# A change to a kernel

A Trainium2 kernel in Tile for eight cores. Each change is traced through the code before it is run; then its result is given, and at the end why.

## The inputs

From the reference program:

~~~python
D_MODEL = 2048
BATCH = 1
SEQ = 512
DEPTH = 1
HEAD_DIM = 128
D_MIX = D_MODEL
D_CONV = D_MIX // 4
D_FOX = (3 * D_MIX) // 8
D_NSA = D_MIX - D_CONV - D_FOX
H_FOX = D_FOX // HEAD_DIM
H_NSA = D_NSA // HEAD_DIM
NSA_KV_HEADS = 2
NSA_GROUP = H_NSA // NSA_KV_HEADS
NSA_KV_DIM = NSA_KV_HEADS * HEAD_DIM
CONV_WIDTH = 3
Q_BLOCK = 128
CMP_LEN = 32
CMP_STRIDE = 16
CMP_HIDDEN = 256
SEL_LEN = 64
SEL_TOPK = 16
WINDOW = 512
REL_BUCKETS = 32
REL_MAX_DIST = 128
NORM_EPS = 1e-6
NEG_BIG = -1e30
FORCED_SCORE = 1e4
N_IN = 4 * D_CONV + 4 * D_FOX + H_FOX + 2 * D_NSA + 6 * NSA_KV_DIM + 3 * H_NSA
kernel_name = "hybrid_conv_fox_nsa_trunk"
_drawn_inputs = setup_float32
def setup_float32(seed: int = 0) -> dict:
    key = jax.random.key(0)
    ks = jax.random.split(key, 18)
    f32 = jnp.float32
    def nrm(k, shape, sc):
        return jax.random.normal(k, shape, f32) * sc
    flat_cmp = CMP_LEN * HEAD_DIM
    return {
        'x': nrm(ks[0], (BATCH, SEQ, D_MODEL), 1.0),
        'c': nrm(ks[1], (BATCH, D_MODEL), 1.0),
        'w_ada': nrm(ks[2], (DEPTH, D_MODEL, 3 * D_MODEL), 0.5 * D_MODEL ** -0.5),
        'b_ada': nrm(ks[3], (DEPTH, 3 * D_MODEL), 0.02),
        'pre_norm': 1.0 + nrm(ks[4], (DEPTH, D_MODEL), 0.05),
        'post_norm': 1.0 + nrm(ks[5], (DEPTH, D_MODEL), 0.05),
        'w_in': nrm(ks[6], (DEPTH, D_MODEL, N_IN), D_MODEL ** -0.5),
        'b_forget': jax.random.uniform(ks[7], (DEPTH, H_FOX), f32, 1.0, 4.0),
        'conv_w': nrm(ks[8], (DEPTH, CONV_WIDTH, D_CONV), CONV_WIDTH ** -0.5),
        'cmp_pe_k': nrm(ks[9], (DEPTH, CMP_LEN, HEAD_DIM), 0.5),
        'cmp_w1_k': nrm(ks[10], (DEPTH, flat_cmp, CMP_HIDDEN), flat_cmp ** -0.5),
        'cmp_w2_k': nrm(ks[11], (DEPTH, CMP_HIDDEN, HEAD_DIM), 2.0 * CMP_HIDDEN ** -0.5),
        'cmp_pe_v': nrm(ks[12], (DEPTH, CMP_LEN, HEAD_DIM), 0.5),
        'cmp_w1_v': nrm(ks[13], (DEPTH, flat_cmp, CMP_HIDDEN), flat_cmp ** -0.5),
        'cmp_w2_v': nrm(ks[14], (DEPTH, CMP_HIDDEN, HEAD_DIM), 2.0 * CMP_HIDDEN ** -0.5),
        'w_out': nrm(ks[15], (DEPTH, D_MIX, D_MODEL), D_MIX ** -0.5),
        'rel_bias': nrm(ks[16], (REL_BUCKETS, H_NSA), 0.5),
    }
def setup_float32(seed=0):
    import zlib
    import numpy as np
    out = dict(_drawn_inputs(seed))
    spreads = {}
    factors = {'post_norm': 3.658, 'cmp_pe_k': 3.112}
    for name, (base, spread) in spreads.items():
        noise = np.random.default_rng([zlib.crc32(name.encode()), seed]).standard_normal(out[name].shape)
        drawn = base * np.exp(spread * noise) if base else spread * noise
        out[name] = __import__('jax').numpy.asarray(drawn.astype(out[name].dtype))
    for name, factor in factors.items():
        out[name] = (out[name] * factor).astype(out[name].dtype)
    return out
def setup_inputs():
    return {k: jnp.asarray(v).astype(jnp.bfloat16) for k, v in setup_float32(0).items()}
~~~

## The kernel

This version passes the check below. Parts that the changes do not touch are left out, as marked.

~~~python
import math
import numpy as np
import concourse.bass as bass
from concourse import mybir
from concourse.kernels.custom_comms.operand import DstId, remote_transfer
from concourse.libnrt import PhysicalAddress, get_dma_mask_from_physical, logical_to_physical_core_id
F32 = mybir.dt.float32
BF = mybir.dt.bfloat16
AF = mybir.ActivationFunctionType
OP = mybir.AluOpType
AX = mybir.AxisListType
GROUP = [list(range(8))]
NEG = -1.0e30
SCALE = 128 ** -0.5
def input_shard_spec():
    c8 = ("core_a", "core_b", "hbm")
    return {
        "x": (None, c8, None),
        "c": (None, c8),
        "w_ada": (None, c8, None),
        "w_out": (None, None, c8),
        "cmp_w1_k": (None, None, ("core_b", "hbm")),
        "cmp_w1_v": (None, None, ("core_b", "hbm")),
    }
def _bucket(n):
    n = np.maximum(n, 0)
    nf = np.maximum(n, 16).astype(np.float32)
    large = 16 + (np.log(nf / np.float32(16)).astype(np.float32) / np.float32(math.log(8.0))
                  * np.float32(16)).astype(np.int32)
    return np.where(n < 16, n, np.minimum(large, 31))
def _tables():
# ... lines 32 to 38 left out
    rev = np.eye(32)[::-1]
    def put(blocks):
        t = np.zeros((128, 128))
        for src, dst in blocks:
            t[32 * src:32 * src + 32, 32 * dst:32 * dst + 32] = rev
        return t
# ... lines 45 to 56 left out
    cy = put([(0, 0), (1, 1)])
    tabs = np.concatenate([t0, t1, t2, t3, ty0, ty5, cx, cy], axis=1)
    isv = np.array([[0, 0, 0], [0, 0, 0], [1, 1, 1], [1, 1, 1],
                    [0, 0, 0], [0, 0, 0], [1, 1, 0], [0, 1, 1]], np.float32)
    rows = np.arange(64)
    percore = np.zeros((8, 128, 7), np.float32)
    for r in range(8):
        q = np.where(rows < 32, 32 * r + rows, 256 + 32 * r + rows - 32)
        percore[r, 0:64, 3] = q >= 31
    percore[:, :, 0:3] = isv[:, None, :]
    percore[:, :, 4:7] = 1.0 - isv[:, None, :]
    return onehot.astype(bf), np.eye(128).astype(bf), tabs.astype(bf), percore
def kernel(tc, ins, outs):
    nc = tc.nc
    out = outs[0]
    x = ins["x"][0]
    w_in = ins["w_in"][0]
    w_ada = ins["w_ada"][0]
    onehot_d, ident_d, tabs_d, percore_d = [nc.inline_tensor(t, name=f"tab{i}") for i, t in enumerate(_tables())]
    def after(inst, other):
        tc.add_manual_dep(inst.ins, other.ins.name,
                          mybir.DependencyInfo(mybir.DependencyClass.Sync, mybir.DependencyReason.DATA),
                          reason="dma order")
        return inst
# ... lines 81 to 85 left out
    ):
        def ct(shape, dt, name, tag=None):
            return cp.tile(shape, dt, name=name, tag=tag or name)
        def mm(shape, dt, name):
            return pp.tile(shape, dt, name=name, tag="mm", bufs=3)
        def ps(shape, dt, name):
            return pp.tile(shape, dt, name=name, tag="s", bufs=3)
        def pt(shape, dt, name):
            return pp.tile(shape, dt, name=name, tag="pt", bufs=2)
# ... lines 95 to 102 left out
        qz = ct([128, 8, 192], BF, "qz")
        cv = ct([128, 8, 136], BF, "cv")
        yall = [ct([128, 16, 8, 32], BF, f"yall{i}") for i in range(2)]
        ssall = [ct([128, 9, 2], F32, f"ssall{i}") for i in range(2)]
        fin = [ct([128, 2, 8, 256], BF, f"fin{i}") for i in range(2)]
        dests = [modall, gateall, xr, xnT, wfg, kvall, fall, hidall, qz, cv, *yall, *ssall, *fin]
        w_v = w_in.rearrange("(k p) c -> p k c", p=128)
        wada_v = w_ada.rearrange("(k p) c -> p k c", p=128)
        with tc.collective(replica_groups=GROUP, shared_outs=[d[:] for d in dests], sems=28) as cc:
            sems = iter(cc.sems)
            def send(dst, src, pat, rearr=False):
                s = next(sems)
                kw = {"rearrange": pat} if rearr else {"repeat": pat}
                inc = cc.remote_dma_broadcast_einops(dst, src, remote_sem=s, **kw)
                cc.wait_inc(s, inc, acquire=[dst])
            xo = ct([64, 2048], BF, "xo")
            nc.sync.dma_start(out=xo[:], in_=x[:, :])
# ... lines 120 to 139 left out
            def load_kv(q):
                k0, k1 = cuts[q], cuts[q + 1]
                return nc.sync.dma_start(out=wkv[:, k0:k1, :], in_=w_v[:, k0:k1, bass.ds(off_kv, 384)])
# ... lines 143 to 150 left out
            def small_loads():
                nc.scalar.dma_start(out=small[0:48, :], in_=ins["b_ada"][0].rearrange("(r p) -> r p", p=128))
                nc.scalar.dma_start(out=small[48:64, :], in_=ins["pre_norm"][0].rearrange("(r p) -> r p", p=128))
                nc.scalar.dma_start(out=small[64:76, :], in_=ins["conv_w"][0].rearrange("j (k p) -> (j k) p", p=128))
                nc.scalar.dma_start(out=rel[0:32, 0:6], in_=ins["rel_bias"][:, :])
# ... lines 156 to 172 left out
            def ada_mm(t0, t1):
                for t in range(t0, t1):
                    for k in range(2):
                        nc.tensor.matmul(pmod[:, t:t + 1], wada[:, k, t * 128:(t + 1) * 128], cT[:, k:k + 1],
                                         start=t == 0 and k == 0, stop=k == 1, skip_group_check=True)
            pwarm = mm([128, 512], F32, "pwarm")
            def spin(n):
                for _ in range(n):
                    nc.tensor.matmul(pwarm[:], ident[:], wada[:, 0, 0:512], start=True, stop=True)
# ... lines 182 to 191 left out
            def send_x(q):
                k0, k1 = cuts[q], cuts[q + 1]
                send(xnT[:, k0:k1], xoT[:, k0:k1], "R p t f -> S p t R f")
# ... lines 195 to 215 left out
                pv = ps([7, 400], F32, "pv")
                nc.tensor.matmul(pv[:], rel[:], onehot[:, hf * 400:(hf + 1) * 400], start=True, stop=True)
                nc.scalar.copy(vb[:, hf * 400:(hf + 1) * 400], pv[:])
            vd = nc.dram_tensor("vd", [7, 800], BF)
# ... lines 220 to 222 left out
            wr = w_in.rearrange("(r j p) c -> r p j c", r=8, p=128)
            nc.sync.dma_start(out=wfgo[:, :, 0:6], in_=wr[bass.ds(pid, 1), :, :, 4352:4358].rearrange("o p j c -> (o p) j c"))
            nc.sync.dma_start(out=wfgo[:, :, 6:24], in_=wr[bass.ds(pid, 1), :, :, 7430:7448].rearrange("o p j c -> (o p) j c"))
            nc.sync.dma_start(out=vd[:, :], in_=vb[:])
            percore = ct([128, 7], F32, "percore")
            nc.sync.dma_start(out=percore[:], in_=percore_d[bass.ds(pid, 1), :, :].rearrange("o p c -> (o p) c"))
            wqz = ct([128, 16, 384], BF, "wqz")
            off_qz = pid * 384 + 2048 + ((pid + 2) // 4) * 1542 + ((pid + 2) // 8) * 12
            for q in range(2):
                nc.sync.dma_start(out=wqz[:, 8 * q:8 * q + 8, :], in_=w_v[:, 8 * q:8 * q + 8, bass.ds(off_qz, 384)])
            FX = ct([128, 768], BF, "FX")
            bx = ct([128, 2, 512], BF, "bx")
# ... lines 235 to 257 left out
            nc.gpsimd.memset(cvs[:, 0, :, 0, 0:2], 0.0)
            nc.gpsimd.memset(FX[0:96, :], 0.0)
            zero6 = ct([6, 512], F32, "zero6")
            nc.gpsimd.memset(zero6[:], 0.0)
            G = ct([128, 2, 5], F32, "G")
            nc.gpsimd.memset(G[:], 1.0)
            for i in range(2):
                nc.gpsimd.memset(ssall[i][:, 8], 1e-6)
            Gc = ct([128, 2, 2], F32, "Gc")
            nc.gpsimd.memset(Gc[:], 0.0)
            kcv = ct([128, 3, 512], BF, "kcv")
            nc.gpsimd.memset(kcv[:, 2, 32:512], 0.0)
            identf = ct([128, 128], F32, "identf")
            nc.gpsimd.tensor_copy(identf[:], ident[:])
            hT = xnT[:].rearrange("p k r f -> p k (r f)")
            kvs = ct([128, 3, 512], BF, "kvs", "t4")
            pk = [mm([128, 512], F32, f"pk{t}") for t in range(3)]
            def kv_mm(k, t):
                nc.tensor.matmul(pk[t][:], wkv[:, k, t * 128:(t + 1) * 128], hT[:, k], start=k == 0, stop=k == 15)
            for k in range(16):
                shift, scale = ash[:, k:k + 1], ash[:, 16 + k:17 + k]
# ... lines 279 to 296 left out
            kts = [wp.tile([128, 512], BF, name="kt", tag="kt", bufs=3) for _ in range(3)]
# ... lines 298 to 319 left out
            def kv_form(t):
                pn_ = pt([128, 512], BF, "pnat")
                for b in range(4):
                    nc.tensor.transpose(pn_[:, b * 128:(b + 1) * 128], kts[t][:, b * 128:(b + 1) * 128], ident[:])
                nc.vector.tensor_scalar(kts[t][:], kts[t][:], percore[:, 4 + t:5 + t], None, OP.mult)
                return nc.vector.scalar_tensor_tensor(kvs[:, t], pn_[:], percore[:, t:t + 1], kts[t][:], OP.mult, OP.add)
            def kv_send(t):
                send(kvall[:, :, t], kvs[:, t], "R p f -> S p R f")
            def qz_mm(pq, t, ks):
                for k in ks:
                    nc.tensor.matmul(pq[:], wqz[:, k, t * 128:(t + 1) * 128], hT[:, k], start=k == 0, stop=k == 15)
            def qz_evac(pq, t):
                v = pq[:].rearrange("p (a s f) -> p s a f", a=2, s=8)
                nc.scalar.copy(qzs[:, 0:4, t], v[:, 0:4])
                return nc.vector.tensor_copy(qzs[:, 4:8, t], v[:, 4:8])
            xc = ct([128, 4, 256], BF, "xc")
            pn = ct([128, 256], BF, "pn")
            wadag = ct([128, 2, 2048], BF, "wadag", "t5")
            pq = ps([128, 512], F32, "pq")
            qz_mm(pq, 0, range(0, 2))
# ... lines 340 to 386 left out
            for i in range(2):
                nc.scalar.copy(xc[64 * i:64 * i + 64], xr[:].rearrange("p (b i) f -> p i b f", i=2)[:, i])
            send(qz[:], qzs[:].rearrange("p s t a f -> p s (t a f)"), "R p S f -> S p R f", rearr=True)
            qzv = qz[:].rearrange("p r (t f) -> p (r t) f", t=3)
            after(nc.sync.dma_start(out=w1[:], in_=ins["cmp_w1_k"][0].rearrange("(l d) h -> d l h", d=128), cond=pid < 4), qz_i)
            nc.sync.dma_start(out=w1[:], in_=ins["cmp_w1_v"][0].rearrange("(l d) h -> d l h", d=128), cond=pid >= 4)
            nc.sync.dma_start(out=wadag[:], in_=wada_v[:, :, 4096:6144])
            nc.sync.dma_start(out=pn[:], in_=ins["post_norm"][:, bass.ds(pid * 256, 256)].to_broadcast([128, 256]))
            def conv_steps():
                for t in range(2):
                    pc = mm([128, 512], F32, "pc")
                    for k in range(16):
                        nc.tensor.matmul(pc[:], wcv[:, k, t * 128:(t + 1) * 128], hT[:, k], start=k == 0, stop=k == 15)
                        if k < 15:
                            yield
                    pcv = pc[:].rearrange("p (a s f) -> p a s f", a=2, s=8)
                    pcs = pc[:].rearrange("p (a s f) -> p s a f", a=2, s=8)
                    nc.scalar.copy(cvs[:, 0:4, t, :, 2:34], pcs[:, 0:4])
                    nc.vector.tensor_copy(cvs[:, 4:8, t, :, 2:34], pcs[:, 4:8])
                    nc.vector.tensor_copy(cvs[:, 1:8, t, 0, 0:2], pcv[:, 0, 0:7, 30:32])
                    nc.vector.tensor_copy(cvs[:, 1:8, t, 1, 0:2], pcv[:, 1, 0:7, 30:32])
                    nc.vector.tensor_copy(cvs[:, 0, t, 1, 0:2], pcv[:, 0, 7, 30:32])
                    yield
                send(cv[:], cvs[:].rearrange("p s t a f -> p s (t a f)"), "R p S f -> S p R f", rearr=True)
            conv_gen = conv_steps()
            def fill(gen, n):
                for _ in range(n):
                    next(gen, None)
            cvv = cv[:].rearrange("p r (t a f) -> p (r t) a f", t=2, a=2)
            qs = ct([128, 12, 64], BF, "qs")
            nc.vector.tensor_scalar(qs[:, 0:6], qzv[:, 0:6], SCALE, None, OP.mult)
            nc.vector.tensor_scalar(qs[:, 6:12], qzv[:, 12:18], SCALE, None, OP.mult)
            zt = ct([128, 12, 64], BF, "zt")
            sz = ct([128, 12, 64], BF, "sz")
            def z_silu(i):
                zin = qzv[:, 6 + 12 * i:12 + 12 * i]
                nc.scalar.activation(zt[:, 6 * i:6 * i + 6], zin, AF.Tanh, scale=0.5)
                nc.gpsimd.tensor_scalar(zt[:, 6 * i:6 * i + 6], zt[:, 6 * i:6 * i + 6], 0.5, 0.5, OP.mult, OP.add)
                nc.gpsimd.tensor_tensor(sz[:, 6 * i:6 * i + 6], zt[:, 6 * i:6 * i + 6], zin, OP.mult)
# ... lines 426 to 431 left out
            def fx(a, w):
                return FX[:, 512:512 + w] if a == 0 else FX[:, 0:w]
            def stage_scores(n):
                a, i = seq[n]
                w = 256 if a == 0 else 512
                us = units[4 * i:4 * i + 4]
                R = 32 * len(us)
                S = st[n]["S"] = ps([128, w], F32, "S")
                first = [[(0, fx(a, w))], [(1, fx(a, w)), (4, by[:, a, 0:w])], [(2, bx[:, a, 0:w])], [(3, bx[:, a, 0:w])], [(5, by[:, a, 0:w])]][i]
                for m, (tb, mv) in enumerate(first):
                    kk = 64 if tb >= 4 else 128
                    nc.tensor.matmul(S[0:R], tabs[0:kk, tb, 0:R], mv, start=m == 0, stop=False, skip_group_check=True)
                for j, (kind, h, br) in enumerate(us):
                    q, k = (qs[:, h], kv[:, h]) if kind == "f" else (qs[:, 6 + h], kv[:, 16 + 4 * br + h // 3])
                    nc.tensor.matmul(S[32 * j:32 * j + 32, :], q[:, 32 * a:32 * a + 32], k[:, 0:w], start=False, stop=True,
                                     tile_position=(0, 32 * j), skip_group_check=True)
            def rows_of(n):
                return 64 if seq[n][1] == 4 else 128
            def stage_max(n):
                R = rows_of(n)
                nm = st[n]["nm"] = wp.tile([128, 1], F32, name="nm", tag="nm", bufs=4)
                nc.vector.tensor_reduce(nm[0:R], st[n]["S"][0:R], AX.X, OP.max, negate=True)
            def stage_exp(n):
                a, i = seq[n]
                R = rows_of(n)
                w = 256 if a == 0 else 512
                P = st[n]["P"] = wp.tile([128, 512], BF, name="P", tag="P", bufs=3)
                sm = st[n]["sm"] = wp.tile([128, 1], F32, name="sm", tag="sm", bufs=4)
                nc.scalar.activation(P[0:R, 0:w], st[n]["S"][0:R], AF.Exp, bias=st[n]["nm"][0:R], accum_out=sm[0:R])
            def stage_norm(n):
                a, i = seq[n]
                R = rows_of(n)
                w = 256 if a == 0 else 512
                rc = wp.tile([128, 1], F32, name="rc", tag="rc", bufs=4)
                nc.vector.reciprocal(rc[0:R], st[n]["sm"][0:R])
                P = st[n]["P"]
                nc.vector.tensor_scalar(P[0:R, 0:w], P[0:R, 0:w], rc[0:R], G[0:R, a, i:i + 1], OP.mult, OP.mult)
            def stage_flip(n):
                a, i = seq[n]
                R = rows_of(n)
                nb = 2 if a == 0 else 4
                pT = pt([128, 4, 128], BF, "pT")
                P = st[n]["P"]
                for b in range(nb):
                    nc.tensor.transpose(pT[:, b, 0:R], P[0:R, b * 128:(b + 1) * 128], ident[0:R, 0:R])
                PT = st[n]["PT"] = wp.tile([128, 4, 128], BF, name="PT", tag="PT", bufs=3)
                if n % 3 == 2:
                    nc.vector.tensor_copy(PT[:, 0:nb, 0:R], pT[:, 0:nb, 0:R])
                else:
                    nc.scalar.copy(PT[:, 0:nb, 0:R], pT[:, 0:nb, 0:R])
            def pv_mm(a, dst, lhsT, rhs):
                nc.tensor.matmul(dst, lhsT, rhs, start=not po_open[a], stop=True, skip_group_check=True)
                po_open[a] = True
            def stage_pv(n):
                a, i = seq[n]
                nb = 2 if a == 0 else 4
                PT = st[n]["PT"]
                if po[a] is None:
                    po[a] = mm([128, 12, 32], F32, f"po{a}")
                us = units[4 * i:4 * i + 4]
                for b in range(nb):
                    if i in (2, 3):
                        h = us[0][1]
                        for br in range(2):
                            pv_mm(a, po[a][:, 6 + h:8 + h], kv[:, 18 + 4 * br + h // 3, b * 128:(b + 1) * 128],
                                  PT[:, b].rearrange("p (x y f) -> p y x f", x=2, y=2)[:, br])
                    else:
                        for j, (kind, h, br) in enumerate(us):
                            vt = 6 + h if kind == "f" else 18 + 4 * br + h // 3
                            pv_mm(a, po[a][:, h if kind == "f" else 6 + h], kv[:, vt, b * 128:(b + 1) * 128], PT[:, b, 32 * j:32 * j + 32])
            def pv_cmp(a):
                for (xx, j0, h, nh) in [(0, 0, 1, 2), (0, 2, 3, 2), (1, 0, 0, 1), (1, 1, 5, 1)]:
                    pv_mm(a, po[a][:, 6 + h:6 + h + nh], vc[:, h // 3], PTc[:, a, xx, 32 * j0:32 * j0 + 32 * nh])
            def y_mul(a, h0, h1):
                nc.vector.tensor_tensor(yT[:, a, 4 + h0:4 + h1], po[a][:, h0:h1], sz[:, h0:h1, 32 * a:32 * a + 32], OP.mult)
            def y_send(a, t0, t1):
                send(yall[a][:, t0:t1], yT[:, a, t0:t1], "R p t f -> S p t R f")
            py = [None, None]
            def out_steps(a, order):
                py[a] = mm([128, 2, 256], F32, f"py{a}")
                for i, t in enumerate(order):
                    for b in range(2):
                        nc.tensor.matmul(py[a][:, b], yall[a][:, t, 4 * b:4 * b + 4].rearrange("p r f -> p (r f)"), wo[:, t],
                                         start=i == 0 and b == 0, stop=i == 15, skip_group_check=True)
                    yield
            rst = [None, None]
            def post_a(a):
                ssl = ct([128, 2], F32, f"ssl{a}")
                yg = ct([128, 2, 256], F32, f"yg{a}", "cum" if a == 0 else "r1")
                jk = ct([128, 2, 256], BF, f"jk{a}")
                nc.scalar.activation(jk[:, 0], py[a][:, 0], AF.Square, scale=2048 ** -0.5, accum_out=ssl[:, 0:1])
                i = nc.scalar.activation(jk[:, 1], py[a][:, 1], AF.Square, scale=2048 ** -0.5, accum_out=ssl[:, 1:2])
                send(ssall[a][:, 0:8], ssl[:], "R p f -> S p R f")
                for b in range(2):
                    nc.vector.tensor_tensor(yg[:, b], py[a][:, b], gg[:], OP.mult)
                return yg, i
            def post_b(a, yg):
                sst = ct([128, 2], F32, f"sst{a}")
                nc.vector.tensor_reduce(sst[:], ssall[a][:].rearrange("p r b -> p b r"), AX.X, OP.add)
                r = ct([128, 2], F32, f"rst{a}")
                nc.gpsimd.tensor_tensor(r[:], sst[:], neghalf[:, 0:2], OP.pow)
                fo = ct([128, 2, 256], BF, f"fo{a}")
                for b in range(2):
                    nc.vector.scalar_tensor_tensor(fo[:, b], yg[:, b], r[:, b:b + 1], xc[:, 2 * a + b], OP.mult, OP.add)
                send_first(fin[a][:], fo[:])
                ov = out[0].rearrange("(b p) (r f) -> p b r f", p=128, r=8)
                for b in range(2):
                    nc.sync.dma_start(out=ov[:, 2 * a + b], in_=fin[a][:, b], cond=pid == 0)
            def send_first(dst, src):
                ss = [next(sems), next(sems)]
                for arm in tc.SwitchCoreId([mybir.EngineType.Pool]):
                    rank = arm.logical % 8
                    chip = [logical_to_physical_core_id(arm.logical - rank + r, arm.node_id_4, trn_type="TRN2") for r in range(8)]
                    pa = PhysicalAddress.from_phys(chip[0])
                    for b in range(2):
                        cc.remote_dma_fused([remote_transfer(
                            dst_ids=[DstId(rid=pa.rid, pnc=pa.pnc)], remote_sem=ss[b].sem, src=src[:, b], dst=dst[:, b, rank],
                            dma_engine_mask=get_dma_mask_from_physical(chip[rank], chip[0]))])
                    if rank == 0:
                        total = sum(get_dma_mask_from_physical(c, chip[0]).bit_count() for c in chip)
                        for b in range(2):
                            cc.wait_inc(ss[b], total, acquire=[dst[:, b]])
            def mlp():
                ph = pt([64, 3, 31], F32, "ph")
                for l in range(32):
                    nc.tensor.matmul(ph[:], w1[:, l], kcv[:, :, l:l + 481:16], start=l == 0, stop=l == 31)
                pb = ct([64, 2], F32, "pb")
                nc.vector.tensor_copy(pb[:, 0:1], ph[:, 2, 0:1])
                nc.vector.tensor_scalar(pb[:, 1:2], pb[:, 0:1], 0.5, None, OP.mult)
                hth = ct([64, 2, 31], F32, "hth")
                nc.scalar.activation(hth[:], ph[:, 0:2], AF.Tanh, bias=pb[:, 1:2], scale=0.5)
                hb = ct([64, 2, 31], F32, "hb")
                nc.vector.tensor_scalar(hb[:], ph[:, 0:2], pb[:, 0:1], None, OP.add)
                hid = ct([64, 62], BF, "hid")
                hid_i = nc.vector.scalar_tensor_tensor(hid[:].rearrange("p (g n) -> p g n", g=2), hth[:], 1.0, hb[:], OP.add, OP.mult)
                send(hidall[:], hid[:], "R p f -> S p R f")
                after(nc.sync.dma_start(out=wo, in_=ins["w_out"][0].rearrange("(k p) c -> p k c", p=128)), hid_i)
            kc = ct([128, 62], BF, "kc")
            vc = ct([31, 2, 128], BF, "vc")
            PTc = ct([31, 2, 2, 128], BF, "PTc")
            def cmp_kv():
                pkc = pt([128, 62], F32, "pkc")
                for r in range(4):
                    nc.tensor.matmul(pkc[:], w2[:, 0, r], hidall[:, r], start=r == 0, stop=r == 3)
                nc.vector.tensor_scalar(kc[:], pkc[:], 0.5, None, OP.mult)
                pvc = pt([31, 2, 128], F32, "pvc")
                for g in range(2):
                    for r in range(4):
                        nc.tensor.matmul(pvc[:, g], hidall[:, 4 + r, g * 31:g * 31 + 31], w2[:, 1, r], start=r == 0, stop=r == 3)
                nc.vector.tensor_scalar(vc[:], pvc[:], 0.5, None, OP.mult)
            def cmp_scores():
                Sc = pt([128, 2, 2, 31], F32, "Sc")
                for a in range(2):
                    nc.tensor.matmul(Sc[:, a, 0], tabs[:, 6], bx[:, a, 31:512:16], start=a == 0, stop=False, skip_group_check=True)
                    nc.tensor.matmul(Sc[:, a, 1], tabs[0:64, 7], by[:, a, 31:512:16], start=False, stop=False, skip_group_check=True)
                    for xx, j, h in [(0, 0, 1), (0, 1, 2), (0, 2, 3), (0, 3, 4), (1, 0, 0), (1, 1, 5)]:
                        nc.tensor.matmul(Sc[32 * j:32 * j + 32, a, xx], qs[:, 6 + h, 32 * a:32 * a + 32], kc[:, (h // 3) * 31:(h // 3) * 31 + 31],
                                         start=False, stop=True, tile_position=(0, 32 * j), skip_group_check=True)
                s4 = Sc[:].rearrange("p a x n -> p (a x) n")
                nmc = ct([128, 4], F32, "nmc")
                nc.vector.tensor_reduce(nmc[:], s4, AX.X, OP.max)
                Pd = ct([128, 4, 31], F32, "Pd")
                nc.vector.tensor_tensor(Pd[:], s4, nmc[:].unsqueeze(2).to_broadcast([128, 4, 31]), OP.subtract)
                nc.scalar.activation(Pd[:], Pd[:], AF.Exp)
                return Pd
            def cmp_norm(Pd):
                smc = ct([128, 4], F32, "smc")
                nc.vector.tensor_reduce(smc[:], Pd[:], AX.X, OP.add)
                nc.vector.reciprocal(smc[:], smc[:])
                nc.vector.tensor_tensor(smc[:], smc[:], Gc[:].rearrange("p a x -> p (a x)"), OP.mult)
                Pc = ct([128, 4, 31], BF, "Pc")
                nc.vector.tensor_tensor(Pc[:], Pd[:], smc[:].unsqueeze(2).to_broadcast([128, 4, 31]), OP.mult)
                return Pc
            def cmp_flip(Pc):
                pTc = pt([31, 4, 128], BF, "pTc")
                for t in range(4):
                    nc.tensor.transpose(pTc[:, t], Pc[:, t], ident[:])
                nc.scalar.copy(PTc[:].rearrange("p a x f -> p (a x) f"), pTc[:])
# ... lines 610 to 612 left out
            czt = ct([128, 4, 2, 32], F32, "czt")
            def conv_gate_t():
                nc.scalar.activation(czt[:], cvv[:, 12:16, :, 2:34], AF.Tanh, scale=0.5)
            def conv_gate_v():
                nc.vector.scalar_tensor_tensor(czt[:], czt[:], 1.0, cvv[:, 12:16, :, 2:34], OP.add, OP.mult)
                nc.vector.scalar_tensor_tensor(czt[:], czt[:], 0.5, cvv[:, 4:8, :, 2:34], OP.mult, OP.mult)
            def conv_gate(a):
                nc.gpsimd.tensor_tensor(cy[:, :, a], cvv[:, 8:12, a], cvv[:, 0:4, a], OP.mult)
                for j in range(3):
                    wj = cw[:, j, :].unsqueeze(2).to_broadcast([128, 4, 32])
                    dst = cz if j == 0 else cz2
                    nc.gpsimd.tensor_tensor(dst[:, :, a], cy[:, :, a, j:j + 32], wj, OP.mult)
                    if j:
                        nc.gpsimd.tensor_tensor(cz[:, :, a], cz[:, :, a], cz2[:, :, a], OP.add)
                nc.gpsimd.tensor_tensor(yT[:, a, 0:4], czt[:, :, a], cz[:, :, a], OP.mult)
            gg = ct([128, 256], F32, "gg")
            def gate_part():
                pgc = pt([128, 16], F32, "pgc")
                for t in range(16):
                    for k in range(2):
                        nc.tensor.matmul(pgc[:, t:t + 1], wadag[:, k, t * 128:(t + 1) * 128], cT[:, k:k + 1],
                                         start=t == 0 and k == 0, stop=k == 1, skip_group_check=True)
                gp = ct([128, 16], F32, "gp")
                nc.vector.tensor_tensor(gp[:], pgc[:], sc[:, 32:48], OP.add)
                send(gateall[:], gp[:], "R p f -> S p R f")
            def gate_row():
                gcol = ct([128, 2], F32, "gcol")
                nc.vector.tensor_reduce(gcol[:], gateall[:, :, bass.ds(pid_v * 2, 2)].rearrange("p r t -> p t r"), AX.X, OP.add)
                pgb = pt([128, 256], F32, "pgb")
                for i in range(2):
                    nc.tensor.matmul(pgb[:, 128 * i:128 * i + 128], gcol[:, i:i + 1].to_broadcast([128, 128]), identf[:],
                                     start=i == 0, stop=True, skip_group_check=True)
                nc.vector.tensor_tensor(gg[:], pgb[:], pn[:], OP.mult)
            def step(n, f1=0, f2=0, gen=None, pv=True):
                if n < 10:
                    stage_scores(n)
                    stage_max(n)
                if 0 <= n - 2 < 10:
                    stage_flip(n - 2)
                if gen:
                    fill(gen, f1)
                if n < 10:
                    stage_exp(n)
                if 0 <= n - 1 < 10:
                    stage_norm(n - 1)
                if pv and 0 <= n - 3 < 10:
                    stage_pv(n - 3)
                if gen:
                    fill(gen, f2)
            fill(conv_gen, 11)
            step(0, 2, 1, conv_gen)
            step(1, 2, 1, conv_gen)
            z_silu(0)
            step(2, 2, 1, conv_gen)
            mlp()
            step(3, 2, 1, conv_gen)
            z_silu(1)
            step(4, 2, 1, conv_gen)
            y_mul(0, 0, 4)
            gate_part()
            step(5, 2, 2, conv_gen)
            y_mul(0, 4, 6)
            y_send(0, 4, 10)
            cmp_kv()
            fill(conv_gen, 5)
            conv_gate_t()
            step(6)
            Pd = cmp_scores()
            conv_gate_v()
            conv_gate(0)
            step(7)
            Pc = cmp_norm(Pd)
            out_a = out_steps(0, list(range(4, 10)) + list(range(10, 16)) + list(range(4)))
            fill(out_a, 4)
            cmp_flip(Pc)
            y_send(0, 0, 4)
            step(8, 2, 0, out_a)
            y_mul(1, 0, 4)
            pv_cmp(0)
            y_mul(0, 6, 12)
            y_send(0, 10, 16)
            conv_gate(1)
            step(9)
            y_mul(1, 4, 6)
            pv_cmp(1)
            y_mul(1, 6, 7)
            y_send(1, 4, 11)
            y_send(1, 0, 4)
            gate_row()
            fill(out_a, 6)
            step(10)
            y_mul(1, 7, 9)
            fill(out_a, 16)
            ygA, _ = post_a(0)
            out_b = out_steps(1, list(range(4, 11)) + list(range(4)) + list(range(11, 16)))
            step(11)
            y_mul(1, 9, 11)
            y_send(1, 11, 15)
            fill(out_b, 5)
            step(12, 0, 0)
            y_mul(1, 11, 12)
            y_send(1, 15, 16)
            post_b(0, ygA)
            fill(out_b, 17)
            ygB, _ = post_a(1)
            post_b(1, ygB)
~~~

## The check

Each version is built for the chip and then run in the instruction-level simulator with its race detector on. The run must end, and the outputs must be finite and agree with the reference within bounds. A version can fail by a data race, a semaphore race, a deadlock, NaN or inf, wrong values, a read of memory that it has not written, or a refusal by the build. The simulator fills memory that was never written with NaN and refuses most reads of bytes that still belong to an earlier tile. Tile gives a tile its slot at its first write; tiles of one tag take their slots in the order in which the code first writes them, while other ready work may be reordered; a deadlock over slots is found when the kernel is built. The race detector takes semaphore waits and drains, with what follows from them, as order. Queue order serves between TensorE's matmuls and transposes, except in the row-tile case below; on another engine it does not order a compute instruction's write after an earlier compute instruction's read, whatever the distance. It also counts as data races, when nothing orders them, two engines on one PSUM bank and 32-partition quadrant, reads included; two matmuls from different row tiles of one tiling mode into one bank and quadrant; and two Pool instructions in which different Q7 cores both read or both write the same 16 partitions, the cores being counted from each operand's start partition. A wait on an engine's compute instruction covers its earlier compute instructions. Most reads of SBUF or PSUM bytes last written under another tensor's name are refused, padding included.

## Change 1, to the kernel above

~~~diff
--- before.py
+++ after.py
@@ -59,12 +59,13 @@
     isv = np.array([[0, 0, 0], [0, 0, 0], [1, 1, 1], [1, 1, 1],
                     [0, 0, 0], [0, 0, 0], [1, 1, 0], [0, 1, 1]], np.float32)
     rows = np.arange(64)
-    percore = np.zeros((8, 128, 7), np.float32)
+    percore = np.zeros((8, 128, 8), np.float32)
     for r in range(8):
         q = np.where(rows < 32, 32 * r + rows, 256 + 32 * r + rows - 32)
         percore[r, 0:64, 3] = q >= 31
     percore[:, :, 0:3] = isv[:, None, :]
     percore[:, :, 4:7] = 1.0 - isv[:, None, :]
+    percore[:, :, 7] = np.where(np.isin(np.arange(8), (0, 1, 4, 5)), SCALE, 1.0)[:, None]
     return onehot.astype(bf), np.eye(128).astype(bf), tabs.astype(bf), percore
 def kernel(tc, ins, outs):
     nc = tc.nc
@@ -103,7 +104,7 @@
         qz = ct([128, 8, 192], BF, "qz")
         cv = ct([128, 8, 136], BF, "cv")
         yall = [ct([128, 16, 8, 32], BF, f"yall{i}") for i in range(2)]
-        ssall = [ct([128, 9, 2], F32, f"ssall{i}") for i in range(2)]
+        ssall = [ct([128, 9, 2], F32, "ssall0")] + [ct([128, 9], F32, f"ssall{i}") for i in (1, 2)]
         fin = [ct([128, 2, 8, 256], BF, f"fin{i}") for i in range(2)]
         dests = [modall, gateall, xr, xnT, wfg, kvall, fall, hidall, qz, cv, *yall, *ssall, *fin]
         w_v = w_in.rearrange("(k p) c -> p k c", p=128)
@@ -224,7 +225,7 @@
             nc.sync.dma_start(out=wfgo[:, :, 0:6], in_=wr[bass.ds(pid, 1), :, :, 4352:4358].rearrange("o p j c -> (o p) j c"))
             nc.sync.dma_start(out=wfgo[:, :, 6:24], in_=wr[bass.ds(pid, 1), :, :, 7430:7448].rearrange("o p j c -> (o p) j c"))
             nc.sync.dma_start(out=vd[:, :], in_=vb[:])
-            percore = ct([128, 7], F32, "percore")
+            percore = ct([128, 8], F32, "percore")
             nc.sync.dma_start(out=percore[:], in_=percore_d[bass.ds(pid, 1), :, :].rearrange("o p c -> (o p) c"))
             wqz = ct([128, 16, 384], BF, "wqz")
             off_qz = pid * 384 + 2048 + ((pid + 2) // 4) * 1542 + ((pid + 2) // 8) * 12
@@ -261,14 +262,12 @@
             nc.gpsimd.memset(zero6[:], 0.0)
             G = ct([128, 2, 5], F32, "G")
             nc.gpsimd.memset(G[:], 1.0)
-            for i in range(2):
-                nc.gpsimd.memset(ssall[i][:, 8], 1e-6)
+            for i in range(3):
+                nc.gpsimd.memset(ssall[i][:, 8:9], 1e-6)
             Gc = ct([128, 2, 2], F32, "Gc")
             nc.gpsimd.memset(Gc[:], 0.0)
             kcv = ct([128, 3, 512], BF, "kcv")
             nc.gpsimd.memset(kcv[:, 2, 32:512], 0.0)
-            identf = ct([128, 128], F32, "identf")
-            nc.gpsimd.tensor_copy(identf[:], ident[:])
             hT = xnT[:].rearrange("p k r f -> p k (r f)")
             kvs = ct([128, 3, 512], BF, "kvs", "t4")
             pk = [mm([128, 512], F32, f"pk{t}") for t in range(3)]
@@ -330,8 +329,8 @@
                     nc.tensor.matmul(pq[:], wqz[:, k, t * 128:(t + 1) * 128], hT[:, k], start=k == 0, stop=k == 15)
             def qz_evac(pq, t):
                 v = pq[:].rearrange("p (a s f) -> p s a f", a=2, s=8)
-                nc.scalar.copy(qzs[:, 0:4, t], v[:, 0:4])
-                return nc.vector.tensor_copy(qzs[:, 4:8, t], v[:, 4:8])
+                nc.scalar.activation(qzs[:, 0:4, t], v[:, 0:4], AF.Copy, scale=percore[:, 7:8])
+                return nc.vector.tensor_scalar(qzs[:, 4:8, t], v[:, 4:8], percore[:, 7:8], None, OP.mult)
             xc = ct([128, 4, 256], BF, "xc")
             pn = ct([128, 256], BF, "pn")
             wadag = ct([128, 2, 2048], BF, "wadag", "t5")
@@ -390,7 +389,7 @@
             qzv = qz[:].rearrange("p r (t f) -> p (r t) f", t=3)
             after(nc.sync.dma_start(out=w1[:], in_=ins["cmp_w1_k"][0].rearrange("(l d) h -> d l h", d=128), cond=pid < 4), qz_i)
             nc.sync.dma_start(out=w1[:], in_=ins["cmp_w1_v"][0].rearrange("(l d) h -> d l h", d=128), cond=pid >= 4)
-            nc.sync.dma_start(out=wadag[:], in_=wada_v[:, :, 4096:6144])
+            nc.sync.dma_start(out=wo, in_=ins["w_out"][0].rearrange("(k p) c -> p k c", p=128))
             nc.sync.dma_start(out=pn[:], in_=ins["post_norm"][:, bass.ds(pid * 256, 256)].to_broadcast([128, 256]))
             def conv_steps():
                 for t in range(2):
@@ -413,9 +412,6 @@
                 for _ in range(n):
                     next(gen, None)
             cvv = cv[:].rearrange("p r (t a f) -> p (r t) a f", t=2, a=2)
-            qs = ct([128, 12, 64], BF, "qs")
-            nc.vector.tensor_scalar(qs[:, 0:6], qzv[:, 0:6], SCALE, None, OP.mult)
-            nc.vector.tensor_scalar(qs[:, 6:12], qzv[:, 12:18], SCALE, None, OP.mult)
             zt = ct([128, 12, 64], BF, "zt")
             sz = ct([128, 12, 64], BF, "sz")
             def z_silu(i):
@@ -442,7 +438,7 @@
                     kk = 64 if tb >= 4 else 128
                     nc.tensor.matmul(S[0:R], tabs[0:kk, tb, 0:R], mv, start=m == 0, stop=False, skip_group_check=True)
                 for j, (kind, h, br) in enumerate(us):
-                    q, k = (qs[:, h], kv[:, h]) if kind == "f" else (qs[:, 6 + h], kv[:, 16 + 4 * br + h // 3])
+                    q, k = (qzv[:, h], kv[:, h]) if kind == "f" else (qzv[:, 12 + h], kv[:, 16 + 4 * br + h // 3])
                     nc.tensor.matmul(S[32 * j:32 * j + 32, :], q[:, 32 * a:32 * a + 32], k[:, 0:w], start=False, stop=True,
                                      tile_position=(0, 32 * j), skip_group_check=True)
             def rows_of(n):
@@ -475,10 +471,7 @@
                 for b in range(nb):
                     nc.tensor.transpose(pT[:, b, 0:R], P[0:R, b * 128:(b + 1) * 128], ident[0:R, 0:R])
                 PT = st[n]["PT"] = wp.tile([128, 4, 128], BF, name="PT", tag="PT", bufs=3)
-                if n % 3 == 2:
-                    nc.vector.tensor_copy(PT[:, 0:nb, 0:R], pT[:, 0:nb, 0:R])
-                else:
-                    nc.scalar.copy(PT[:, 0:nb, 0:R], pT[:, 0:nb, 0:R])
+                nc.scalar.copy(PT[:, 0:nb, 0:R], pT[:, 0:nb, 0:R])
             def pv_mm(a, dst, lhsT, rhs):
                 nc.tensor.matmul(dst, lhsT, rhs, start=not po_open[a], stop=True, skip_group_check=True)
                 po_open[a] = True
@@ -509,48 +502,75 @@
             py = [None, None]
             def out_steps(a, order):
                 py[a] = mm([128, 2, 256], F32, f"py{a}")
-                for i, t in enumerate(order):
+                def one(i, t, b):
+                    nc.tensor.matmul(py[a][:, b], yall[a][:, t, 4 * b:4 * b + 4].rearrange("p r f -> p (r f)"), wo[:, t],
+                                     start=i == 0 and b == 0, stop=i == 15, skip_group_check=True)
+                if a == 0:
+                    for i, t in enumerate(order):
+                        for b in range(2):
+                            one(i, t, b)
+                        yield
+                else:
                     for b in range(2):
-                        nc.tensor.matmul(py[a][:, b], yall[a][:, t, 4 * b:4 * b + 4].rearrange("p r f -> p (r f)"), wo[:, t],
-                                         start=i == 0 and b == 0, stop=i == 15, skip_group_check=True)
-                    yield
-            rst = [None, None]
-            def post_a(a):
-                ssl = ct([128, 2], F32, f"ssl{a}")
-                yg = ct([128, 2, 256], F32, f"yg{a}", "cum" if a == 0 else "r1")
-                jk = ct([128, 2, 256], BF, f"jk{a}")
-                nc.scalar.activation(jk[:, 0], py[a][:, 0], AF.Square, scale=2048 ** -0.5, accum_out=ssl[:, 0:1])
-                i = nc.scalar.activation(jk[:, 1], py[a][:, 1], AF.Square, scale=2048 ** -0.5, accum_out=ssl[:, 1:2])
-                send(ssall[a][:, 0:8], ssl[:], "R p f -> S p R f")
-                for b in range(2):
-                    nc.vector.tensor_tensor(yg[:, b], py[a][:, b], gg[:], OP.mult)
-                return yg, i
-            def post_b(a, yg):
-                sst = ct([128, 2], F32, f"sst{a}")
-                nc.vector.tensor_reduce(sst[:], ssall[a][:].rearrange("p r b -> p b r"), AX.X, OP.add)
-                r = ct([128, 2], F32, f"rst{a}")
-                nc.gpsimd.tensor_tensor(r[:], sst[:], neghalf[:, 0:2], OP.pow)
-                fo = ct([128, 2, 256], BF, f"fo{a}")
-                for b in range(2):
-                    nc.vector.scalar_tensor_tensor(fo[:, b], yg[:, b], r[:, b:b + 1], xc[:, 2 * a + b], OP.mult, OP.add)
-                send_first(fin[a][:], fo[:])
-                ov = out[0].rearrange("(b p) (r f) -> p b r f", p=128, r=8)
-                for b in range(2):
-                    nc.sync.dma_start(out=ov[:, 2 * a + b], in_=fin[a][:, b], cond=pid == 0)
-            def send_first(dst, src):
-                ss = [next(sems), next(sems)]
+                        for i, t in enumerate(order):
+                            one(i, t, b)
+                            if i % 2:
+                                yield
+            yg = [ct([128, 2, 256], F32, "yg0", "cum"), ct([128, 2, 256], F32, "yg1", "r1")]
+            jk = ct([128, 4, 256], BF, "jk")
+            ssl = [ct([128, 2], F32, "sslA")] + [ct([128, 1], F32, f"ssl{i}") for i in (1, 2)]
+            sst = ct([128, 4], F32, "sst")
+            rst = [ct([128, 2], F32, "rst0")] + [ct([128, 1], F32, f"rst{i}") for i in (1, 2)]
+            fo = [[ct([128, 256], BF, f"fo{a}{b}") for b in range(2)] for a in range(2)]
+            ov = out[0].rearrange("(b p) (r f) -> p b r f", p=128, r=8)
+            def square(a, b, dst):
+                nc.scalar.activation(jk[:, 2 * a + b], py[a][:, b], AF.Square, scale=2048 ** -0.5, accum_out=dst)
+            def gate_y(a, b):
+                nc.vector.tensor_tensor(yg[a][:, b], py[a][:, b], gg[:], OP.mult)
+            def finish(a, b, r):
+                nc.vector.scalar_tensor_tensor(fo[a][b][:], yg[a][:, b], r, xc[:, 2 * a + b], OP.mult, OP.add)
+            def store(a, b):
+                nc.sync.dma_start(out=ov[:, 2 * a + b], in_=fin[a][:, b], cond=pid == 0)
+            def send_first(*blocks):
+                ss = [next(sems) for _ in blocks]
                 for arm in tc.SwitchCoreId([mybir.EngineType.Pool]):
                     rank = arm.logical % 8
                     chip = [logical_to_physical_core_id(arm.logical - rank + r, arm.node_id_4, trn_type="TRN2") for r in range(8)]
                     pa = PhysicalAddress.from_phys(chip[0])
-                    for b in range(2):
+                    for s, (a, b) in zip(ss, blocks):
                         cc.remote_dma_fused([remote_transfer(
-                            dst_ids=[DstId(rid=pa.rid, pnc=pa.pnc)], remote_sem=ss[b].sem, src=src[:, b], dst=dst[:, b, rank],
+                            dst_ids=[DstId(rid=pa.rid, pnc=pa.pnc)], remote_sem=s.sem, src=fo[a][b][:], dst=fin[a][:, b, rank],
                             dma_engine_mask=get_dma_mask_from_physical(chip[rank], chip[0]))])
                     if rank == 0:
                         total = sum(get_dma_mask_from_physical(c, chip[0]).bit_count() for c in chip)
-                        for b in range(2):
-                            cc.wait_inc(ss[b], total, acquire=[dst[:, b]])
+                        for s, (a, b) in zip(ss, blocks):
+                            cc.wait_inc(s, total, acquire=[fin[a][:, b]])
+            def post_a0():
+                for b in range(2):
+                    square(0, b, ssl[0][:, b:b + 1])
+                send(ssall[0][:, 0:8], ssl[0][:], "R p f -> S p R f")
+                for b in range(2):
+                    gate_y(0, b)
+            def post_b0():
+                nc.vector.tensor_reduce(sst[:, 0:2], ssall[0][:].rearrange("p r b -> p b r"), AX.X, OP.add)
+                nc.gpsimd.tensor_tensor(rst[0][:], sst[:, 0:2], neghalf[:, 0:2], OP.pow)
+            def post_c0():
+                for b in range(2):
+                    finish(0, b, rst[0][:, b:b + 1])
+                send_first((0, 0), (0, 1))
+                store(0, 0)
+                store(0, 1)
+            def post_a1(b):
+                square(1, b, ssl[1 + b][:])
+                send(ssall[1 + b][:, 0:8], ssl[1 + b][:], "R p f -> S p (R f)")
+                gate_y(1, b)
+            def post_b1(b):
+                nc.vector.tensor_reduce(sst[:, 2 + b:3 + b], ssall[1 + b][:], AX.X, OP.add)
+                nc.gpsimd.tensor_tensor(rst[1 + b][:], sst[:, 2 + b:3 + b], neghalf[:, 0:1], OP.pow)
+            def post_c1(b):
+                finish(1, b, rst[1 + b][:])
+                send_first((1, b))
+                store(1, b)
             def mlp():
                 ph = pt([64, 3, 31], F32, "ph")
                 for l in range(32):
@@ -565,7 +585,7 @@
                 hid = ct([64, 62], BF, "hid")
                 hid_i = nc.vector.scalar_tensor_tensor(hid[:].rearrange("p (g n) -> p g n", g=2), hth[:], 1.0, hb[:], OP.add, OP.mult)
                 send(hidall[:], hid[:], "R p f -> S p R f")
-                after(nc.sync.dma_start(out=wo, in_=ins["w_out"][0].rearrange("(k p) c -> p k c", p=128)), hid_i)
+                after(nc.sync.dma_start(out=wadag[:], in_=wada_v[:, :, 4096:6144]), hid_i)
             kc = ct([128, 62], BF, "kc")
             vc = ct([31, 2, 128], BF, "vc")
             PTc = ct([31, 2, 2, 128], BF, "PTc")
@@ -585,7 +605,7 @@
                     nc.tensor.matmul(Sc[:, a, 0], tabs[:, 6], bx[:, a, 31:512:16], start=a == 0, stop=False, skip_group_check=True)
                     nc.tensor.matmul(Sc[:, a, 1], tabs[0:64, 7], by[:, a, 31:512:16], start=False, stop=False, skip_group_check=True)
                     for xx, j, h in [(0, 0, 1), (0, 1, 2), (0, 2, 3), (0, 3, 4), (1, 0, 0), (1, 1, 5)]:
-                        nc.tensor.matmul(Sc[32 * j:32 * j + 32, a, xx], qs[:, 6 + h, 32 * a:32 * a + 32], kc[:, (h // 3) * 31:(h // 3) * 31 + 31],
+                        nc.tensor.matmul(Sc[32 * j:32 * j + 32, a, xx], qzv[:, 12 + h, 32 * a:32 * a + 32], kc[:, (h // 3) * 31:(h // 3) * 31 + 31],
                                          start=False, stop=True, tile_position=(0, 32 * j), skip_group_check=True)
                 s4 = Sc[:].rearrange("p a x n -> p (a x) n")
                 nmc = ct([128, 4], F32, "nmc")
@@ -626,6 +646,7 @@
                         nc.gpsimd.tensor_tensor(cz[:, :, a], cz[:, :, a], cz2[:, :, a], OP.add)
                 nc.gpsimd.tensor_tensor(yT[:, a, 0:4], czt[:, :, a], cz[:, :, a], OP.mult)
             gg = ct([128, 256], F32, "gg")
+            gd = nc.dram_tensor("gd", [2, 128], F32)
             def gate_part():
                 pgc = pt([128, 16], F32, "pgc")
                 for t in range(16):
@@ -638,81 +659,113 @@
             def gate_row():
                 gcol = ct([128, 2], F32, "gcol")
                 nc.vector.tensor_reduce(gcol[:], gateall[:, :, bass.ds(pid_v * 2, 2)].rearrange("p r t -> p t r"), AX.X, OP.add)
-                pgb = pt([128, 256], F32, "pgb")
-                for i in range(2):
-                    nc.tensor.matmul(pgb[:, 128 * i:128 * i + 128], gcol[:, i:i + 1].to_broadcast([128, 128]), identf[:],
-                                     start=i == 0, stop=True, skip_group_check=True)
-                nc.vector.tensor_tensor(gg[:], pgb[:], pn[:], OP.mult)
-            def step(n, f1=0, f2=0, gen=None, pv=True):
-                if n < 10:
-                    stage_scores(n)
-                    stage_max(n)
-                if 0 <= n - 2 < 10:
-                    stage_flip(n - 2)
-                if gen:
-                    fill(gen, f1)
-                if n < 10:
-                    stage_exp(n)
-                if 0 <= n - 1 < 10:
-                    stage_norm(n - 1)
-                if pv and 0 <= n - 3 < 10:
-                    stage_pv(n - 3)
-                if gen:
-                    fill(gen, f2)
-            fill(conv_gen, 11)
-            step(0, 2, 1, conv_gen)
-            step(1, 2, 1, conv_gen)
+                nc.sync.dma_start(out=gd.rearrange("t p -> p t"), in_=gcol[:])
+                nc.sync.dma_start(out=gg[:], in_=gd.rearrange("t p -> (t p)").unsqueeze(0).to_broadcast([128, 256]))
+            def gate_norm():
+                nc.gpsimd.tensor_tensor(gg[:], gg[:], pn[:], OP.mult)
+            def fc(n):
+                fill(conv_gen, n)
+            def sm(n):
+                stage_scores(n)
+                stage_max(n)
+            fc(11)
             z_silu(0)
-            step(2, 2, 1, conv_gen)
+            sm(0)
+            stage_exp(0)
+            fc(3)
+            sm(1)
+            stage_norm(0)
+            fc(3)
+            stage_exp(1)
+            sm(2)
+            stage_flip(0)
+            stage_norm(1)
+            fc(3)
+            stage_exp(2)
+            stage_flip(1)
+            stage_pv(0)
+            sm(3)
+            stage_norm(2)
             mlp()
-            step(3, 2, 1, conv_gen)
+            stage_exp(3)
+            stage_flip(2)
+            stage_pv(1)
+            sm(4)
+            stage_norm(3)
+            y_mul(0, 0, 6)
+            y_send(0, 4, 10)
             z_silu(1)
-            step(4, 2, 1, conv_gen)
-            y_mul(0, 0, 4)
+            fc(3)
+            stage_exp(4)
+            stage_flip(3)
+            stage_pv(2)
+            sm(5)
+            stage_norm(4)
+            fc(3)
+            stage_exp(5)
+            stage_flip(4)
+            stage_pv(3)
+            sm(6)
+            stage_norm(5)
+            fc(7)
+            conv_gate_t()
+            stage_exp(6)
+            stage_pv(4)
+            cmp_kv()
+            stage_flip(5)
+            sm(7)
+            Pd = cmp_scores()
+            stage_norm(6)
+            stage_pv(5)
+            stage_exp(7)
+            stage_flip(6)
+            Pc = cmp_norm(Pd)
             gate_part()
-            step(5, 2, 2, conv_gen)
-            y_mul(0, 4, 6)
-            y_send(0, 4, 10)
-            cmp_kv()
-            fill(conv_gen, 5)
-            conv_gate_t()
-            step(6)
-            Pd = cmp_scores()
+            sm(8)
+            stage_norm(7)
+            stage_pv(6)
+            cmp_flip(Pc)
+            stage_exp(8)
+            y_mul(1, 0, 6)
+            y_send(1, 4, 10)
             conv_gate_v()
-            conv_gate(0)
-            step(7)
-            Pc = cmp_norm(Pd)
-            out_a = out_steps(0, list(range(4, 10)) + list(range(10, 16)) + list(range(4)))
-            fill(out_a, 4)
-            cmp_flip(Pc)
-            y_send(0, 0, 4)
-            step(8, 2, 0, out_a)
-            y_mul(1, 0, 4)
+            stage_flip(7)
             pv_cmp(0)
             y_mul(0, 6, 12)
             y_send(0, 10, 16)
+            conv_gate(0)
+            sm(9)
+            stage_norm(8)
+            stage_pv(7)
+            pv_cmp(1)
+            stage_exp(9)
+            y_send(0, 0, 4)
             conv_gate(1)
-            step(9)
-            y_mul(1, 4, 6)
-            pv_cmp(1)
-            y_mul(1, 6, 7)
-            y_send(1, 4, 11)
+            gate_row()
+            out_a = out_steps(0, list(range(4, 16)) + list(range(4)))
+            fill(out_a, 2)
+            stage_flip(8)
+            fill(out_a, 4)
+            stage_norm(9)
+            stage_pv(8)
+            fill(out_a, 2)
+            stage_flip(9)
+            fill(out_a, 4)
+            stage_pv(9)
+            y_mul(1, 6, 12)
+            y_send(1, 10, 16)
             y_send(1, 0, 4)
-            gate_row()
-            fill(out_a, 6)
-            step(10)
-            y_mul(1, 7, 9)
-            fill(out_a, 16)
-            ygA, _ = post_a(0)
-            out_b = out_steps(1, list(range(4, 11)) + list(range(4)) + list(range(11, 16)))
-            step(11)
-            y_mul(1, 9, 11)
-            y_send(1, 11, 15)
-            fill(out_b, 5)
-            step(12, 0, 0)
-            y_mul(1, 11, 12)
-            y_send(1, 15, 16)
-            post_b(0, ygA)
-            fill(out_b, 17)
-            ygB, _ = post_a(1)
-            post_b(1, ygB)
+            gate_norm()
+            fill(out_a, 17)
+            post_a0()
+            out_b = out_steps(1, list(range(4, 10)) + list(range(4)) + list(range(10, 16)))
+            fill(out_b, 8)
+            post_b0()
+            post_a1(0)
+            post_c0()
+            fill(out_b, 9)
+            post_a1(1)
+            post_b1(0)
+            post_c1(0)
+            post_b1(1)
+            post_c1(1)
~~~

### Trace

1. The diff, in its order.
 - `_tables`: `percore` widens to 8 columns. Column 7 is SCALE for cores 0, 1, 4, 5 and 1.0 for the others; the tile widens with it.
 - `ssall`: one [128,9,2] and two [128,9] tiles, with three memsets of column 8. `identf` goes.
 - `qz_evac` scales by column 7; `qs` goes; scores read `qzv`.
 - The loads of `wo` and `wadag` swap places.
 - `stage_flip` evacuates on ScalarE only.
 - `out_steps(1)` runs b outermost. The tail is split into `post_*0` and `post_*1(b)`, and `send_first` takes blocks.
 - `gate_row` goes through DRAM `gd`; `gate_norm` runs on Pool.
 - The schedule is written out by hand.

2. Is column 7 right? `qzv` flattens (r t) with t=3. Tiles 0–5 come from cores 0–1, 6–11 from 2–3, 12–17 from 4–5, 18–23 from 6–7. The old code scaled 0:6 and 12:18, so q is on cores 0, 1, 4, 5. `z_silu` reads 6:12 and 18:24, factor 1.0. Scores read `qzv[:, h]` and `qzv[:, 12 + h]`, the same heads as `qs[:, h]` and `qs[:, 6 + h]`. Scaling now precedes the one bf16 rounding, so the values agree closely.

3. Are the scale operands legal? `percore[:, 7:8]` is [128,1] F32, loaded by a sync DMA ahead of `qz_evac` in the code. The Trainium skill's ScalarE page allows scale as a per-partition pointer; VectorE takes a [P,1] scalar with one PSUM tensor input. `AF.Copy` with a pointer scale has special operand handling that is not spelled out; a small doubt remains.

4. Semaphores, sems=28. Old tail: seven `y_send`, two `ssall`, four in `send_first` = 13. New: `y_send` for (0,4,10), (1,4,10), (0,10,16), (0,0,4), (1,10,16), (1,0,4) = 6; `ssall` 3; `send_first` 2+1+1 = 4. That is 13 again, each with its own semaphore, so the iterator does not run out.

5. The `ssall` bytes. Sends write `[:, 0:8]`, the memset writes `8:9`, the reduce reads all nine. "R p f -> S p (R f)" with f=1 and R=8 gives [128,8], which fits. The composed output axis is new among the printed repeat patterns; the mapping itself is sound. Each `post_b1(b)` reads after `wait_inc` with `acquire=[dst]`, and `neghalf[:, 0:1]` matches [128,1].

6. Conv generator: each t has 15+1 yields, 32 in all, and the 33rd `next` sends. The fills are 11+3+3+3+3+3+7 = 33, so the send is emitted before `conv_gate_t`. Gate t, then v, then `conv_gate(0)` and `conv_gate(1)` precede `y_send(0,0,4)` and `y_send(1,0,4)`.

7. Is each stage emitted after its producer? n=0: exp0, norm0, flip0, pv0. n=5: sm5, norm4, exp5, sm6, norm5, flip5, pv5. n=9: sm9, exp9, norm9, flip9, pv9. No flip precedes its norm and no pv precedes its flip.

8. Does `y_mul(0,0,6)` after pv1 read complete sums? `seq` and `units` are left out. The old trailing order (pv6 before heads 4–6, pv7 before 7–8, pv8 before 9–10, pv9 before 11) fits a=0 first, i ascending, then a=1. Then pv0 and pv1 finish fox heads 0–5 of a=0, and pv5 and pv6 those of a=1 before `y_mul(1,0,6)`. The old code's delay to pv2 for heads 4–5 is slack on that reading; `seq` itself is unseen.

9. Slots. Tag "s", 3: at most two S tiles live. Tag "pt", 2: pT, ph, pkc, pvc, Sc, pgc and pTc are each evacuated with no later PE work needed. P, 3: exp3 comes after flip0 and flip1; exp9 after flip7. PT, 3: pv0 precedes flip2, pv8 precedes flip9, two live at most. Tag "mm", 3: pc0, pc1, po0 fill it; po1 takes pc0's slot, py0 takes pc1's, py1 takes po0's after `y_mul(0,6,12)`. No cycle.

10. Bank of `py[1]`: [128,2,256] F32 is 2048 bytes, one bank. Start is set only at i=0, b=0, clearing the whole bank's bits. Half b=0 ends at the 8th yield, which is exactly `fill(out_b, 8)`. Then `square` and `gate_y` read half 0, and `fill(out_b, 9)` writes half 1. The first b=1 matmul has no start and finds its bits clear, so it overwrites, per the Trainium skill's PSUM page. Does the PE write collide with those reads? Both halves are one tile, and Tile serialises same-bank accesses of two engines, ScalarE against VectorE reads included.

11. `wo` loaded earlier: could it overwrite something still needed? Its definition is left out, written as a view. Conv operands `wcv` and `hT` are read after both the old load and the new one, so neither can be its storage. The qz matmuls reading `wqz` precede `send(qz...)`. What is read only between the two points includes `w1` (4096 bytes per partition against 8192 for `wo`) and `kcv`; neither has room. `wadag` now waits on `hid_i` and is written before `gate_part` reads it.

12. `gd`: F32 [2,128] receives `gcol` as gd[t,p]; flattened it gives index 128t+p, which is what the identity matmul produced. `pn` is sliced at pid*256 the same way. Does anything order the read after the write? The two DMAs on sync are not ordered by the queue. The `vd` write has its return value discarded, so no printed manual edge can start from it; its order comes from Tile's access tracking, which covers `gd` likewise. The 4-byte strided destination costs a descriptor per element, 256 in all, far below 65,535.

13. `gate_norm` runs on Pool over SBUF operands starting at partition 0, after the DMA into `gg` and before `gate_y`. No PSUM is involved. The removed `identf` and `qs` leave no printed reader.

14. Cross-core cycle: core 0 waits inside the first switch for `fo` of all cores. Those need `ssall[0]`, sent in `post_a0` before it. `post_a1(0)`'s send also precedes the switch; `post_a1(1)`'s send comes after, and no core's first `send_first` needs it. No loop of waits.

15. `yg` declared earlier under "cum" and "r1" takes its slot only at `gate_y`. `fo[a][b]` and `fin[a][:, b, rank]` are both [128,256]. Space falls by `identf` and `qs`, with only small new tiles.

16. Weighing: no printed line yields a certain fault. The riskiest new access is the `gd` round trip, closed by Tile's tracking of DRAM accesses, followed by the half-bank reads of `py[1]`, closed by same-bank serialisation. Residual doubt sits with builder acceptance (the (R f) pattern, Copy with a pointer scale, the strided store) and the unseen `seq`. The forecast is a pass.

Verdict before the run: it passes the check (chance of passing: 82 in 100).

### Result

The version passed the check.

## Why change 1 passed

A near version read memory that it had not written, or went out of bounds:

~~~text
concourse.bass_interp.WorkerFailure: Worker process crashed during simulation: 1 (exit code 1), 2 (exit code 1), 3 (exit code 1), 4 (exit code 1), 5 (exit code 1), 6 (exit code 1), 7 (exit code 1), 8 (exit code 1)
Worker 1 raised RuntimeError: Attempt to read data for sbuf tensor cv_114 (id: 15) accessed memory that's uninitialized
(The other workers' errors are in this exception's `raised`, and on stderr.)
~~~

From that version to this one:

~~~diff
--- before.py
+++ after.py
@@ -708,5 +708,5 @@
             sm(6)
             stage_norm(5)
-            fc(6)
+            fc(7)
             conv_gate_t()
             stage_exp(6)
~~~

The easiest break is the hand-counted drive of `conv_steps`. Per `t` it yields 15 times under `if k < 15` and once after the copies, 32 in all. `send(cv[:], ...)` stands after the last yield, so the 33rd `next` emits it. The `fc` calls before `conv_gate_t()` give 11+3+3+3+3+3+7 = 33, exactly enough. The kernel before the change pulled 11 + 5·3 + 4 + 5 = 35, two spare, harmless because `next(gen, None)` ignores exhaustion.

With `fc(6)` the sum is 32: the generator stops at its last yield, the evacuations into `cvs` exist, and no later `fc` emits the send. Nothing then writes `cv` on any core. All eight workers crashed; the one error printed, worker 1's, names "sbuf tensor cv_114" as "uninitialized". It names no reader; likely `conv_gate_t`, the first printed read, through `cvv[:, 12:16, :, 2:34]`.

The deciding rule comes from the code: code after a generator's last yield needs one more `next` than there are yields. That the unwritten read is refused comes from the message.

On a chip. No chip run of this version is shown, and a pass in the simulator leaves that open.

The trace in hindsight. Step 6 decided it: 32 yields, 33 pulls, send emitted before `conv_gate_t`. Step 14 is false in "core 0 waits inside the first switch": `cc.wait_inc` by default only declares the count, and core 0's later reads and writes of `fin[a][:, b]`, such as the `store` DMAs, wait for it; the finding of no cycle stands. Step 8 rested on the unseen `seq` and `units`, step 11 on the unseen `wo`, step 5 partly on the unseen `neghalf`. The pass settles for build and simulator the `(R f)` pattern, `AF.Copy` with a pointer scale, the strided `gd` store and the heads that `y_mul(0, 0, 6)` reads.

To carry over. When a change re-counts the pulls on a generator that emits instructions, count its yields and add one for code after the last yield, then check that the total is reached before the first reader of what that code writes.
